# A change to a kernel

A Trainium2 kernel in raw Bass for eight cores. Each change is traced through the code before it is run; then its result is given, and at the end why.

## The inputs

From the reference program:

~~~python
D_MODEL = 2048
BATCH = 1
SEQ = 512
DEPTH = 1
N_MEM = 256
HEAD_DIM = 128
GDN_HEADS = 8
SB_HEADS = 4
MEM_HEADS = 4
GDN_WIDTH = GDN_HEADS * HEAD_DIM
SB_WIDTH = SB_HEADS * HEAD_DIM
MEM_WIDTH = MEM_HEADS * HEAD_DIM
MIX_WIDTH = GDN_WIDTH + SB_WIDTH + MEM_WIDTH
IN_COLS = 4 * GDN_WIDTH + 2 * GDN_HEADS + 3 * SB_WIDTH + MEM_WIDTH
CONV_WIDTH = 4
GDN_CHUNK = 64
SB_BLOCK = 128
PEER_HEADS = 8
PEER_N_KEYS = 128
PEER_N_EXPERTS = PEER_N_KEYS * PEER_N_KEYS
PEER_TOPK = 16
PEER_D_HALF = 128
PEER_D_QUERY = 2 * PEER_D_HALF
PEER_TOKEN_BLOCK = 128
DEEPNORM_ALPHA = (2 * DEPTH) ** 0.25
DEEPNORM_BETA = (8 * DEPTH) ** -0.25
LN_EPS = 1e-5
RMS_EPS = 1e-6
kernel_name = 'hybrid_gdn_stickbreak_mem_peer_deepnorm'
_drawn_inputs = setup_inputs
def setup_inputs(seed: int = 0) -> dict:
    key = jax.random.key(seed)
    ks = jax.random.split(key, 32)
    f32 = jnp.float32
    L = DEPTH
    def nrm(k, shape, scale):
        return jax.random.normal(k, shape, f32) * scale
    def gain(k, shape):
        return 1.0 + 0.02 * jax.random.normal(k, shape, f32)
    def bias(k, shape):
        return 0.02 * jax.random.normal(k, shape, f32)
    dt = jnp.exp(jax.random.uniform(ks[6], (L, GDN_HEADS), f32, math.log(1e-3), math.log(1e-1)))
    return {
        'x': nrm(ks[0], (BATCH, SEQ, D_MODEL), 1.0),
        'mem': nrm(ks[1], (BATCH, N_MEM, D_MODEL), 1.0),
        'ln_emb_w': gain(ks[2], (D_MODEL,)),
        'ln_emb_b': bias(ks[3], (D_MODEL,)),
        'w_in': nrm(ks[4], (L, D_MODEL, IN_COLS), D_MODEL ** -0.5),
        'conv_w': nrm(ks[5], (L, CONV_WIDTH, 3 * GDN_WIDTH), CONV_WIDTH ** -0.5),
        'a_log': jnp.log(jax.random.uniform(ks[7], (L, GDN_HEADS), f32, 1.0, 16.0)),
        'dt_bias': dt + jnp.log(-jnp.expm1(-dt)),
        'gdn_norm_w': gain(ks[8], (L, HEAD_DIM)),
        'sb_norm_w': gain(ks[9], (L, SB_WIDTH)),
        'mem_norm_w': gain(ks[10], (L, MEM_WIDTH)),
        'ln_mem_w': gain(ks[11], (L, D_MODEL)),
        'ln_mem_b': bias(ks[12], (L, D_MODEL)),
        'w_mem_kv': nrm(ks[13], (L, D_MODEL, 2 * MEM_WIDTH), D_MODEL ** -0.5),
        'w_out': nrm(ks[14], (L, MIX_WIDTH, D_MODEL), MIX_WIDTH ** -0.5 * DEEPNORM_BETA),
        'ln1_w': gain(ks[15], (L, D_MODEL)),
        'ln1_b': bias(ks[16], (L, D_MODEL)),
        'peer_wq': nrm(ks[17], (L, D_MODEL, PEER_HEADS * PEER_D_QUERY), D_MODEL ** -0.5),
        'peer_keys1': nrm(ks[18], (L, PEER_N_KEYS, PEER_D_HALF), PEER_D_HALF ** -0.5),
        'peer_keys2': nrm(ks[19], (L, PEER_N_KEYS, PEER_D_HALF), PEER_D_HALF ** -0.5),
        'peer_u': nrm(ks[20], (L, PEER_N_EXPERTS, D_MODEL), D_MODEL ** -0.5),
        'peer_v': nrm(ks[21], (L, PEER_N_EXPERTS, D_MODEL), DEEPNORM_BETA),
        'ln2_w': gain(ks[22], (L, D_MODEL)),
        'ln2_b': bias(ks[23], (L, D_MODEL)),
    }
def setup_inputs(seed=0):
    import zlib
    import numpy as np
    out = dict(_drawn_inputs(seed))
    spreads = {}
    factors = {'gdn_norm_w': 3.017,
     'sb_norm_w': 3.048,
     'mem_norm_w': 2.969,
     'ln2_w': 2.826,
     'ln2_b': 2.879}
    for name, (base, spread) in spreads.items():
        noise = np.random.default_rng([zlib.crc32(name.encode()), seed]).standard_normal(out[name].shape)
        drawn = base * np.exp(spread * noise) if base else spread * noise
        out[name] = __import__('jax').numpy.asarray(drawn.astype(out[name].dtype))
    for name, factor in factors.items():
        out[name] = (out[name] * factor).astype(out[name].dtype)
    return out
~~~

## The kernel

This version passes the check below. Parts that the changes do not touch are left out, as marked.

~~~python
from contextlib import ExitStack, contextmanager
import numpy as np
import concourse.bass as bass
from concourse import mybir
F32 = mybir.dt.float32
F32R = mybir.dt.float32r
U32 = mybir.dt.uint32
ALU = mybir.AluOpType
ACT = mybir.ActivationFunctionType
AX_X = mybir.AxisListType.X
CORES = 8
P = 128
T = 512
OWN = T // CORES
# ... lines 15 to 17 left out
D = 2048
KD = D // P
M = 256
MB = M // P
GH, SH, MH = 8, 4, 4
HEADS = GH + SH + MH
# ... lines 24 to 26 left out
PH, KEYS, TOPK = 8, 128, 16
EXPERTS = KEYS * KEYS
HALVES = P // OWN
PICKS = TOPK // HALVES
STEPS = PH * PICKS
UNIT = 2048
COLS = 512
DB = D // COLS
KQ = UNIT // COLS
LN_EPS, RMS_EPS = 1e-5, 1e-6
ALPHA = 2.0 ** 0.25
SCALE = float(P) ** -0.5
# ... lines 39 to 45 stand in the diff
U_SQ, U_MQ, U_SK, U_SV = range(4)
U_Q, U_K, U_V, U_Z = range(4)
UNITS_MEM, UNITS_ATT, UNITS_GDN, UNITS_OUT, UNITS_Q = 2 * MH, 4 * SH, 4 * GH, DB * HEADS // KQ, 2 * PH
EARLY_HEADS = [*range(GH, HEADS), *range(GH - 1)]
# ... lines 50 to 56 stand in the diff
Q0 = OUT0 + UNITS_OUT
IS_SPLIT = [True] * UNITS_MEM + [u in (U_SK, U_SV) for _ in range(SH) for u in range(4)]
IS_SPLIT += [u in (U_K, U_V) for _ in range(GH) for u in range(4)]
# ... lines 60 to 72 stand in the diff
AHEAD = 31
FILLS = [[6] + [5] * 16 + [5] * 2 + [4] + [3, 4, 3, 4, 3, 4, 3] + [2, 2]] * (GH - 2)
FILLS += [[6] + [5] * 16 + [5] * 2 + [2] + [1] * 7 + [1, 0], [3] + [2] * 2 + [4, 5] * 7 + [4] * 2 + [4] + [3] * 7 + [0]]
SHARED, SHARE = range(2, UNITS_MEM), 1408
PLAIN_START = 6
def over_blocks(tile):
    return tile.unsqueeze(1).to_broadcast([P, TB, tile.shape[-1]])
def over_columns(col):
    return col.unsqueeze(2).to_broadcast([P, TB, P])
def blocks(tile):
    return tile.rearrange("p (b n) -> p b n", b=TB)
def twice(tile):
    return tile.unsqueeze(1).to_broadcast([P, HALVES, OWN])
class Chain:
    def __init__(self, eng, sem):
        self.eng, self.sem, self.n = eng, sem, 0
    def mark(self, ins):
        self.n += 1
        ins.then_inc(self.sem, 1)
    def wait(self):
        self.eng.wait_ge(self.sem, self.n)
# ... lines 94 to 99 left out
        ctx.semaphores = []
# ... lines 101 to 103 left out
def phase_semaphore(nc, ctx, name):
    ctx.semaphores.append(nc.alloc_semaphore(name))
    return ctx.semaphores[-1]
class Core:
    def __init__(self, nc, ctx, dram):
        self.nc, self.dram = nc, dram
        def sb(name, shape, dt=F32):
# ... lines 111 to 116 stand in the diff
        self.tri_ge = sb("tri_ge", [P, P])
        self.half_neg = sb("half_neg", [P, TB + 1])
# ... lines 119 to 146 stand in the diff
        if c < GDN0:
            return self.dram["w_att"][c - ATT0]
        if c < OUT0:
            return self.dram["w_gdn"][c - GDN0]
# ... lines 151 to 162 stand in the diff
    def wait_loaded(self, eng, c):
# ... lines 164 to 178 stand in the diff
    def split_lo(self, eng, c):
        hi, lo = self.parts(c)
        eng.wait_ge(self.s_hi, ORDER[c] + 1)
        cols = slice(0, SHARE if c in SHARED else UNIT)
        eng.tensor_tensor(lo[:, cols], self.slot(c)[:, cols], hi[:, cols].bitcast(F32), ALU.subtract).then_inc(self.s_lo, PIECES)
    def split_piece(self, eng, c, i):
        hi, lo = self.parts(c)
        cols = slice(i * PIECE, (i + 1) * PIECE)
        if i == 0:
            eng.wait_ge(self.s_hi, ORDER[c] + 1)
        eng.tensor_tensor(lo[:, cols], self.slot(c)[:, cols], hi[:, cols].bitcast(F32), ALU.subtract).then_inc(self.s_lo, 1)
    def split_rest(self, eng, c):
        hi, lo = self.parts(c)
        eng.wait_ge(self.s_hi, ORDER[c] + 1)
        eng.tensor_tensor(lo[:, SHARE:], self.slot(c)[:, SHARE:], hi[:, SHARE:].bitcast(F32), ALU.subtract).then_inc(self.s_rest, 1)
    def wait_split(self, eng, c):
        eng.wait_ge(self.s_lo, PIECES * (ORDER[c] + 1))
        if c in SHARED:
            eng.wait_ge(self.s_rest, SHARED.index(c) + 1)
    def project_split(self, pe, out, c, hi, lo, part=(0, SPLIT_MM)):
        w_hi, w_lo = self.parts(c)
        for m in range(*part):
# ... lines 201 to 206 left out
            if m == SPLIT_MM - 1:
                mm.then_inc(self.s_split_used, 1)
    def project_plain(self, pe, out, c, x, part=(0, PLAIN_MM)):
        for k in range(*part):
# ... lines 211 to 213 left out
            if k == PLAIN_MM - 1:
                mm.then_inc(self.s_plain_used, 1)
def constants(core):
    nc = core.nc
    with phase(nc) as ctx:
# ... lines 219 to 221 left out
        def _(pool):
# ... lines 223 to 239 left out
class LayerNorm:
# ... lines 241 to 243 left out
        self.core, self.slots = core, slots
# ... lines 245 to 254 left out
    def variance(self, dve, chain, n, rows=P):
        m = n % self.slots
        chain.link(dve.bn_aggr(self.mean_var[0:rows, m, :], self.stats[0:rows, m, :, :]))
        dve.tensor_scalar(self.var[0:rows, m, :], self.mean_var[0:rows, m, 1:2], LN_EPS, None, ALU.add).then_inc(self.s_var, 1)
    def power(self, pool, n, rows=P):
        m = n % self.slots
        pool.wait_ge(self.s_var, n + 1)
        pool.tensor_tensor(self.rstd[0:rows, m, :], self.var[0:rows, m, :], self.core.half_neg[0:rows, 0:1], ALU.pow).then_inc(self.s_rstd, 1)
    def shift_of(self, dve, n, rows=P):
        m = n % self.slots
        dve.wait_ge(self.s_rstd, n + 1)
        dve.scalar_tensor_tensor(out=self.shift[0:rows, m, :], in0=self.mean_var[0:rows, m, 0:1], scalar=-1.0,
                                 in1=self.rstd[0:rows, m, :], op0=ALU.mult, op1=ALU.mult).then_inc(self.s_shift, 1)
    def scale(self, act, n, out, x, rows=P):
        m = n % self.slots
        act.wait_ge(self.s_shift, n + 1)
        act.activation(out, x, ACT.Identity, scale=self.rstd[0:rows, m, :], bias=self.shift[0:rows, m, :]).then_inc(self.s_scaled, 1)
    def center(self, dve, out, x, weight, rows=P):
        dve.scalar_tensor_tensor(out=out, in0=x, scalar=self.mean_var[0:rows, 0, 0:1], in1=weight,
                                 op0=ALU.subtract, op1=ALU.mult).then_inc(self.s_scaled, 1)
    def finish(self, dve, n, x, bias, signal, rows=P):
# ... lines 276 to 278 left out
    def weigh(self, eng, n, x, weight):
        eng.wait_ge(self.s_scaled, n + 1)
        eng.tensor_tensor(x, x, weight, ALU.mult).then_inc(self.s_weighed, 1)
    def add_bias(self, eng, n, x, bias, signal):
        eng.wait_ge(self.s_weighed, n + 1)
        eng.tensor_tensor(x, x, bias, ALU.add).then_inc(signal, 1)
def embed(core):
    nc, dram = core.nc, core.dram
    tiles = [("mem", b) for b in range(MB)] + [("x", b) for b in range(TB)]
    OWN_TILE = len(tiles) - 1
    SLOTS, BANKS = 3, 4
    with phase(nc) as ctx:
        def sb(name, shape, dt=F32):
            return ctx.enter_context(nc.sbuf_tensor(name, shape, dt))
        def sem(name):
            return phase_semaphore(nc, ctx, "embed_" + name)
        mem_hi, mem_lo = sb("mem_hi", [P, KD, M], F32R), sb("mem_lo", [P, KD, M], F32R)
        rows = [core.raw[:, EARLY, :], core.raw[:, EARLY + 3, :], core.h1[:, :]]
# ... lines 297 to 303 left out
        s_row, s_kept = [sem(f"rows_loaded{r}") for r in range(SLOTS)], sem("own_rows_kept")
        s_normed, s_turned, s_t_hi, s_t_lo = sem("rows_normed"), sem("rows_turned"), sem("turned_hi"), sem("turned_lo")
# ... lines 306 to 314 left out
        def _(sp):
            def load_rows(n):
                kind, b = tiles[n]
                sp.dma_start(row(n), dram[kind][b * P:(b + 1) * P, :]).then_inc(s_row[n % SLOTS], 16)
            def load_params(tile, name, signal):
                sp.dma_start(tile, dram[name].partition_broadcast(P)).then_inc(signal, 16)
            sp.dma_start(mem_weight_row, dram["ln_mem_w"].unsqueeze(0)).then_inc(s_mem_weight, 16)
# ... lines 322 to 324 left out
            sp.dma_start(real[:, :], dram["real_rows"]).then_inc(s_real, 16)
# ... lines 326 to 330 left out
            sp.wait_ge(s_normed, MB)
            load_params(bias, "ln_emb_b", s_bias)
            for n in range(SLOTS, len(tiles)):
                sp.wait_ge(s_turned, 4 * (n - SLOTS + 1))
# ... lines 335 to 346 left out
        def _(pool):
# ... lines 348 to 361 left out
        def _(pe):
# ... lines 363 to 391 left out
        def slots(n, q):
            kind, b = tiles[n]
            hi, lo = (core.act_hi, core.act_lo) if kind == "x" else (mem_hi, mem_lo)
            return [a[:, 4 * q:4 * q + 4, b * P:(b + 1) * P] for a in (hi, lo)]
        @block.scalar
        def _(act):
# ... lines 398 to 425 left out
        def _(dve):
# ... lines 427 to 433 left out
            def low_parts(n):
                for q in range(4):
                    u = 4 * n + q
                    dve.wait_ge(s_t_hi, u + 1)
                    hi, lo = slots(n, q)
# ... lines 439 to 477 left out
def attention(core):
    nc, dram = core.nc, core.dram
    bank = core.bank
    with phase(nc) as ctx:
        def sb(name, shape, dt=F32):
            return ctx.enter_context(nc.sbuf_tensor(name, shape, dt))
        def sem(name):
            return phase_semaphore(nc, ctx, "attention_" + name)
# ... lines 486 to 493 left out
        before, not_before = sb("before", [P, OWN]), sb("not_before", [P, OWN])
# ... lines 495 to 524 left out
        def _(sp):
# ... lines 526 to 531 left out
        def _(pe):
# ... lines 533 to 617 left out
        def _(act):
            act.preload_act_table_set("natural_log_exp_and_others")
            def copied(c, dst, src, signal, scale=1.0):
                act.wait_ge(core.s_split_used if IS_SPLIT[c] else core.s_plain_used, ORDER[c] + 1)
                act.activation(dst, src, ACT.Copy, scale=scale).then_inc(signal, 1)
            def take_turned(s):
                act.wait_ge(s_svt, s + 1)
                act.activation(svt[:, :, :], blocks(SVT_PS), ACT.Copy).then_inc(s_svt_sb, 1)
                act.wait_ge(s_probt, s + 1)
                act.activation(prob_t[:, :, :], PROBT_PS, ACT.Copy).then_inc(s_probt_sb, 1)
# ... lines 628 to 630 left out
            act.activation(wg_parts[:, :, 0, :], wg[:, :, :], ACT.Copy).then_inc(s_g_split, 1)
            for s in range(SH):
# ... lines 633 to 638 left out
                act.activation(z[:, :, :], Z_PS, ACT.Copy).then_inc(s_z_sb, 1)
# ... lines 640 to 644 left out
                act.activation(mvt[:, :, :], MVT_PS.rearrange("p (b n) -> p b n", b=MB), ACT.Copy).then_inc(s_mvt_sb, 1)
# ... lines 646 to 654 left out
        def _(dve):
            def norm(s):
# ... lines 657 to 667 left out
                dve.tensor_tensor(o[:, :, :], o[:, :, :], rstd[:, :].unsqueeze(2).to_broadcast([OWN, 2, P]), ALU.mult).then_inc(s_on, 1)
            def weigh(s):
                dve.wait_ge(s_turned, s + 1)
                for kind, head in ((MEM, GH + SH + s), (STICK, GH + s)):
                    hi, lo = core.o_parts[:, head, 0, :], core.o_parts[:, head, 1, :]
                    w = norm_w[:, 2 * s + kind:2 * s + kind + 1]
                    dve.tensor_scalar(hi, OT_PS[:, kind, :], w, None, ALU.mult).then_inc(s_ot, 1)
# ... lines 675 to 702 left out
        def _(pool):
# ... lines 704 to 707 left out
            pool.tensor_tensor(before[:, :], core.tri_le[:, P - OWN:P], core.ident[:, P - OWN:P], ALU.subtract).then_inc(s_const, 1)
            pool.wait_ge(s_const, 1)
            pool.tensor_scalar(not_before[:, :], before[:, :], 1e30, -1e30, ALU.mult, ALU.add).then_inc(s_const, 1)
            pool.wait_ge(s_const, 2)
            core.split_lo(pool, unit(0, U_SV))
            for s in range(SH):
# ... lines 714 to 716 left out
                pool.tensor_tensor(soft[:, LAST, :], soft[:, LAST, :], before[:, :], ALU.mult).then_inc(s_masked, 1)
# ... lines 718 to 722 left out
def delta_net(core):
    nc, dram = core.nc, core.dram
    bank = core.bank
    Q, K, V, Z = U_Q, U_K, U_V, U_Z
    with phase(nc) as ctx:
        def sb(name, shape, dt=F32):
            return ctx.enter_context(nc.sbuf_tensor(name, shape, dt))
        def sem(name):
            return phase_semaphore(nc, ctx, "delta_" + name)
# ... lines 732 to 762 left out
        s_conv, s_tanh, s_y = ([sem(f"{n}_{x}") for x in "qkvz"] for n in ("conv", "tanh", "silu"))
# ... lines 764 to 771 left out
        s_v_mm, s_v, s_s_mm, s_s = sem("v_new_mm"), sem("v_new_ready"), sem("state_mm"), sem("state_ready")
        s_o_mm, s_o, s_o_sq, s_ms, s_rstd, s_on, s_o_turned, s_ot = (
            sem("o_" + n) for n in ("mm", "scaled", "square_sums", "mean_squares", "rstd", "normed", "turned", "gated"))
        s_rows, s_mixed, s_partial = sem("own_rows_loaded"), sem("columns_mixed"), sem("partial_added")
        block = ctx.enter_context(nc.Block())
        def unit(h, u):
# ... lines 778 to 784 stand in the diff
        def kind(k):
            return gate_cols[:, :, k, :].rearrange("p h b -> p b h")
        def per_head(row):
            return row.unsqueeze(1).to_broadcast([P, TB, GH])
        def quarter(tile, n, half):
            return tile[0:P // 2, n * P + half * (P // 2):n * P + (half + 1) * (P // 2)]
        def quarters(tile, half):
            return tile[0:P // 2, :].rearrange("p (b a n) -> p b a n", b=TB, a=2)[:, :, half, :]
        y_k, y_v = y_kv[:, 0, :], y_kv[:, 1, :]
        in_own = slice(FIRST_OWN, T)
        PRE = {Q: pre_q[:, :], K: pre_kv[:, 0, :], V: pre_kv[:, 1, :], Z: pre_z[:, :]}
        Y = {Q: y_q[:, :], K: y_k, V: y_v, Z: y_z[:, :]}
# ... lines 797 to 800 left out
        def load_runs(eng, h):
            rows = dram["run_rows"].rearrange("(b h) p -> h b p", h=GH)[h]
            eng.dma_start(log_run[:, :].rearrange("p (b n) -> p b n", b=TB), rows.partition_broadcast(P)).then_inc(s_log_run, 16)
        @block.sync
        def _(sp):
            sp.dma_start(dt_bias[:, :], dram["dt_bias"].partition_broadcast(P)).then_inc(s_g_in, 16)
            sp.dma_start(a_log[:, :], dram["a_log"].partition_broadcast(P)).then_inc(s_g_in, 16)
            sp.dma_start(conv_w[:, :, :, :].rearrange("p h c k -> p (h c k)"), dram["conv_w"]).then_inc(s_params, 16)
            sp.dma_start(norm_w[:, :], dram["gdn_norm_w"]).then_inc(s_params, 16)
            sp.dma_start(core.h1[0:OWN, :], dram["h_kept"]).then_inc(s_rows, 16)
            sp.wait_ge(s_run_rows, 1)
# ... lines 812 to 823 stand in the diff
            def broadcast_betas(h):
                pe.wait_ge(s_beta_row, h + 1)
                pe.matmul(bank[:, 3, :], core.ones[:, :], beta_row[:, :, :], start=True, stop=True).then_inc(s_beta_b, 1)
            def turn_keys(h):
# ... lines 828 to 830 left out
                for n in range(TB):
                    mm = pe.transpose(chunk(bank[:, 6, :], n), chunk(y_k, n), core.ident[:, :])
# ... lines 833 to 836 left out
            def project(h, u, part=None):
                if part is None or part[0] == 0:
                    before = {Q: (V, h), K: (Z, h), V: (Q, h + 1), Z: (K, h + 1)}[u]
                    if before[1]:
                        pe.wait_ge(s_copied[before[0]], before[1])
# ... lines 842 to 854 left out
            def mix(n):
                b, term = MIX[n]
                d, i = divmod(b, len(EARLY_HEADS))
                c, place = OUT0 + b // KQ, b % KQ
# ... lines 859 to 873 left out
                if place == KQ - 1 and term != 0:
                    mm.then_inc(core.s_plain_used if term is None else core.s_split_used, 1)
# ... lines 876 to 890 left out
            def turn_outputs(h):
                pe.wait_ge(s_on, h + 1)
                pe.transpose(OT_PS, o[:, :], core.ident[0:OWN, 0:OWN]).then_inc(s_o_turned, 1)
            def turn(h):
                more = h + 1 < GH
                places = iter(FILLS[h])
# ... lines 897 to 943 left out
                for n in range(TB):
# ... lines 945 to 956 left out
                    pe.wait_ge(s_v, TB * h + n + 1)
# ... lines 958 to 979 left out
            flat = glog[:, :, :].rearrange("p b h -> p (b h)")
            pe.matmul(bank[0:TB * GH, 2, 0:P], flat, core.tri_le[:, :], start=True, stop=True).then_inc(s_g_sums, 1)
# ... lines 982 to 997 left out
        def _(act):
# ... lines 999 to 1085 left out
        def _(dve):
            chain = Chain(dve, s_chain)
            def conv(h, x, some):
                if some[0] == 0:
                    dve.wait_ge(s_copied[x], h + 1)
                for tap in some:
                    src, w = PRE[x][:, tap:tap + WIDE[x]], conv_w[:, h, x, tap:tap + 1]
                    if tap == 0:
                        ins = dve.tensor_scalar(Y[x], src, w, None, ALU.mult)
                    else:
                        ins = dve.scalar_tensor_tensor(out=Y[x], in0=src, scalar=w, in1=Y[x], op0=ALU.mult, op1=ALU.add)
# ... lines 1097 to 1137 left out
            def apply_gate(h):
# ... lines 1139 to 1142 left out
                else:
                    hi, lo = core.o_parts[:, h, 0, :], core.o_parts[:, h, 1, :]
# ... lines 1145 to 1154 left out
            def turn(h):
# ... lines 1156 to 1231 left out
                for n in range(TB):
                    dve.wait_ge(s_v_mm, TB * h + n + 1)
                    dve.tensor_copy(chunk(v_new, n), chunk(bank[:, 7, :], n)).then_inc(s_v, 1)
# ... lines 1235 to 1257 left out
            def add_partial(d):
# ... lines 1259 to 1262 left out
                else:
                    dve.wait_ge(core.s_split_used, ORDER[OUT0 + EARLY_BLOCKS // KQ - 1] + 1)
# ... lines 1265 to 1267 left out
            def link(ins):
                g_links[0] += 1
                ins.then_inc(s_g_dve, 1)
# ... lines 1271 to 1321 left out
        def _(pool):
# ... lines 1323 to 1362 left out
            power(GH - 1)
def project_queries(core, pe, h1_t, h, some):
    for k in some:
        i, j = divmod(k, KD // 2)
# ... lines 1367 to 1374 stand in the diff
    nc, dram, h1 = core.nc, core.dram, core.h1
    bank = core.bank
    with phase(nc) as ctx:
        def sb(name, shape, dt=F32):
            return ctx.enter_context(nc.sbuf_tensor(name, shape, dt))
        def sem(name):
            return phase_semaphore(nc, ctx, "mix_out_" + name)
        ln_w, ln_b = core.ln1_params()
        ln = LayerNorm(core, ctx, "ln1", 1)
        s_chain, s_mixed, s_normed = (sem(n) for n in ("dve_chain", "columns_mixed", "h1_normed"))
        s_turned, s_kept = sem("h1_turned"), sem("h1_t_copied")
        block = ctx.enter_context(nc.Block())
        QUARTER_KD = KD // DB
        last_unit = Q0 - 1
        def cols(tile, d):
            return tile[:, d * COLS:(d + 1) * COLS]
# ... lines 1391 to 1402 stand in the diff
            for d in range(DB):
                mm = pe.matmul(bank[:, OUT_BANK[d], :], core.o_last[:, :, :].rearrange("p a n -> p (a n)"),
                               cols(core.slot(last_unit), d), start=False, stop=True)
                mm.then_inc(s_mixed if d < DB - 1 else core.s_plain_used, 1)
            for d in range(DB):
                pe.wait_ge(s_normed, d + 1)
                for j in range(QUARTER_KD):
                    k = QUARTER_KD * d + j
                    mm = pe.transpose(bank[:, 4 + d, j * P:(j + 1) * P], h1[:, k * P:(k + 1) * P], core.ident[:, :])
# ... lines 1412 to 1415 left out
            pe.wait_ge(s_kept, DB)
            project_queries(core, pe, h1_t, 0, range(KD - QUARTER_KD, KD))
        @block.scalar
        def _(act):
            for d in range(DB):
                act.wait_ge(s_turned, d + 1)
                act.activation(h1_t[:, QUARTER_KD * d:QUARTER_KD * (d + 1), :],
                               bank[:, 4 + d, :].rearrange("p (k n) -> p k n", k=QUARTER_KD), ACT.Copy).then_inc(s_kept, 1)
        @block.vector
        def _(dve):
            chain = Chain(dve, s_chain)
            for d in range(DB):
                if d < DB - 1:
                    dve.wait_ge(s_mixed, d + 1)
                else:
                    dve.wait_ge(core.s_plain_used, ORDER[last_unit] + 1)
# ... lines 1432 to 1435 left out
            for some in (range(DB // 2), range(DB // 2, DB)):
                for d in some:
                    ln.center(dve, cols(h1, d), bank[:, OUT_BANK[d], :], cols(ln_w, d))
                dve.wait_ge(ln.s_rstd, 1)
                for d in some:
                    ln.finish(dve, d, cols(h1, d), cols(ln_b, d), s_normed)
        @block.gpsimd
        def _(pool):
            ln.power(pool, 0)
# ... lines 1445 to 1459 stand in the diff
        rank_i, rank = sb("rank_i", [P, 2, TOPK], U32), sb("rank", [P, 2, TOPK])
        hit, chosen = sb("hit", [P, 2, C]), sb("chosen", [P, 2, TOPK])
# ... lines 1462 to 1473 stand in the diff
        s_folded, s_normed, s_iota = sem("halves_folded"), sem("out_normed"), sem("iota_made")
# ... lines 1475 to 1486 stand in the diff
                sp.wait_ge(s_normed, d + 1)
                sp.dma_start(dram["out"][:, d * COLS:(d + 1) * COLS], cols(out_rows, d)).then_inc(core.s_out, 16)
            sp.wait_ge(core.s_out, 16 * DB)
# ... lines 1490 to 1547 stand in the diff
            def top16(x, spare, val, idx, n):
                for b in range(n):
                    chain.mark(dve.max(val[:, b, 0:8], x[:, b, :]))
                chain.wait()
                for b in range(n):
                    chain.mark(dve.max_index(idx[:, b, 0:8], val[:, b, 0:8], x[:, b, :]))
                    chain.mark(dve.match_replace(spare[:, b, :], val[:, b, 0:8], x[:, b, :], NEG))
                chain.wait()
                for b in range(n):
                    chain.mark(dve.max(val[:, b, 8:16], spare[:, b, :]))
                chain.wait()
                for b in range(n):
                    chain.mark(dve.max_index(idx[:, b, 8:16], val[:, b, 8:16], spare[:, b, :]))
                chain.wait()
# ... lines 1562 to 1569 stand in the diff
                dve.wait_ge(s_read, h + 1)
                top16(cand, cand_left, top, pos, 1)
                chain.mark(dve.tensor_scalar(rank_i[:, 0, :], pos[:, 0, :], 4, None, ALU.logical_shift_right))
                chain.mark(dve.tensor_scalar(rank_i[:, 1, :], pos[:, 0, :], TOPK - 1, None, ALU.bitwise_and))
                dve.tensor_tensor(gate[:, :], top[:, 0, :], top[:, 0, 0:1].to_broadcast([P, TOPK]), ALU.subtract).then_inc(s_shifted, 1)
                chain.wait()
                chain.link(dve.tensor_copy(rank[:, :, :], rank_i[:, :, :]))
                chain.link(dve.tensor_tensor(hits, rank[:, :, :].unsqueeze(3).to_broadcast(pair),
                                             iota[:, :].unsqueeze(1).unsqueeze(1).to_broadcast(pair), ALU.is_equal))
                chain.link(dve.tensor_tensor(hits, hits, best_f[:, :, :].unsqueeze(2).to_broadcast(pair), ALU.mult))
                chain.link(dve.tensor_reduce(chosen[:, :, :], hits, AX_X, ALU.add))
                here = slice(PICKS * h, PICKS * (h + 1))
                for half in range(HALVES):
                    rows, mine = slice(half * OWN, (half + 1) * OWN), slice(half * PICKS, (half + 1) * PICKS)
                    dve.scalar_tensor_tensor(out=expert[rows, here], in0=chosen[rows, 0, mine], scalar=float(KEYS), in1=chosen[rows, 1, mine],
                                             op0=ALU.mult, op1=ALU.add).then_inc(s_expert, 1)
                dve.wait_ge(s_exp, h + 1)
                chain.link(dve.reciprocal(inv[:, :], total[:, :]))
                for half in range(HALVES):
                    rows, mine = slice(half * OWN, (half + 1) * OWN), slice(half * PICKS, (half + 1) * PICKS)
# ... lines 1590 to 1596 stand in the diff
                here = slice(GROUP * g, GROUP * (g + 1))
                dve.wait_ge(s_gelu, g + 1)
                dve.wait_ge(s_gates, HALVES * (GROUP * g // PICKS + 1))
                dve.tensor_tensor(weights[:, here], dots[:, here], gates[:, here], ALU.mult).then_inc(s_weights, 1)
            def accumulate(e):
                dve.wait_ge(s_v[e % V_SLOTS], 16 * (e // V_SLOTS + 1))
# ... lines 1603 to 1609 stand in the diff
                    dot(i)
                if i >= LAG:
                    if (i - LAG) % GROUP == 0:
                        weigh((i - LAG) // GROUP)
                    accumulate(i - LAG)
# ... lines 1615 to 1619 left out
            dve.tensor_scalar(acc[:, :], h1[:, :], first_half[:, :], None, ALU.mult).then_inc(s_acc, 1)
            for h in range(PH):
# ... lines 1622 to 1625 left out
            for i in range(STEPS, STEPS + LAG):
                step(i)
            for d in range(DB):
# ... lines 1629 to 1633 left out
            for d in range(DB):
                ln.center(dve, cols(out_rows, d), bank[0:OWN, 4 + d, :], cols(ln_w, d), OWN)
            dve.wait_ge(ln.s_rstd, 1)
            for d in range(DB):
# ... lines 1638 to 1646 stand in the diff
                if i < STEPS:
                    if i % PICKS == 0:
# ... lines 1649 to 1660 stand in the diff
        core = Core(nc, ctx, dram)
        constants(core)
        with ExitStack() as act_ctx:
            core.open_activations(act_ctx)
            with ExitStack() as mem_ctx:
                core.open_memory(mem_ctx)
                embed(core)
# ... lines 1668 to 1674 stand in the diff
def kernel(**inputs):
    import concourse.bacc as bacc
    from concourse.bass_utils import run_bass_kernel_spmd
    a = {k: np.asarray(v) for k, v in inputs.items()}
    def by_column_block(w):
        n = w.shape[1] // P
        return w.reshape(KD, P, n, P).transpose(2, 1, 0, 3).reshape(n, P, UNIT)
    def by_head_block(w):
        w = w.reshape(HEADS, P, DB, COLS)
        early = w[EARLY_HEADS].transpose(2, 0, 1, 3).reshape(EARLY_BLOCKS // KQ, KQ, P, COLS)
        return np.concatenate([early.transpose(0, 2, 1, 3).reshape(-1, P, UNIT), w[GH - 1].reshape(1, P, UNIT)])
# ... lines 1686 to 1692 left out
    shared = {
# ... lines 1694 to 1701 left out
        "att_norm_w": np.stack([a["mem_norm_w"][0].reshape(MH, P), a["sb_norm_w"][0].reshape(SH, P)],
                               axis=1).reshape(MH + SH, P).T,
# ... lines 1704 to 1713 left out
    for core in range(CORES):
# ... lines 1715 to 1721 left out
    dram = {name[3:]: nc.dram_tensor(name, v.shape, F32, kind="ExternalInput").ap() for name, v in maps[0].items()}
    dram["h_kept"] = nc.dram_tensor("h_kept", (OWN, D), F32).ap()
    dram["run_rows"] = nc.dram_tensor("run_rows", (TB * GH, P), F32).ap()
    dram["out"] = nc.dram_tensor("out", (OWN, D), F32, kind="ExternalOutput").ap()
# ... lines 1726 to 1728 left out
~~~

## The check

Each version is built for the chip and then run in the instruction-level simulator with its race detector on. The run must end, and the outputs must be finite and agree with the reference within bounds. A version can fail by a data race, a semaphore race, a deadlock, NaN or inf, wrong values, a read of memory that it has not written, or a refusal by the build. The simulator fills memory that was never written with NaN and refuses most reads of bytes that still belong to an earlier tile. The race detector takes semaphore waits and drains, with what follows from them, as order. Queue order serves between TensorE's matmuls and transposes, except in the row-tile case below; on another engine it does not order a compute instruction's write after an earlier compute instruction's read, whatever the distance. It also counts as data races, when nothing orders them, two engines on one PSUM bank and 32-partition quadrant, reads included; two matmuls from different row tiles of one tiling mode into one bank and quadrant; and two Pool instructions in which different Q7 cores both read or both write the same 16 partitions, the cores being counted from each operand's start partition. A wait on an engine's compute instruction covers its earlier compute instructions. Most reads of SBUF or PSUM bytes last written under another tensor's name are refused, padding included.

## Change 1, to the kernel above

~~~diff
--- before.py
+++ after.py
@@ -39,7 +39,8 @@
 NEG = -3.0e38
 RAW = 6
 EARLY = RAW - 4
-LATE_RAW = 5
+HI_SLOT, LO_SLOT, PART_SLOT = RAW, RAW + 4, RAW + 8
+SLOTS = RAW + 12
 G_RUN, G_BETA_HALF, G_NEG_BETA, G_BETA_EXP, G_TO_END, G_TOTAL = range(6)
 G_KINDS = 6
 U_MK, U_MV = range(2)
@@ -50,7 +51,7 @@
 EARLY_BLOCKS = DB * len(EARLY_HEADS)
 GATES_BANK = 6
 OUT_BANK = (2, 3, 0, 1)
-QUERY_BANK, SCORE_BANK = OUT_BANK[0], (0, 3)
+QUERY_BANK, SCORE_BANK = ((2, 3), (0, 1)), 4
 ATT0 = UNITS_MEM
 GDN0 = ATT0 + UNITS_ATT
 OUT0 = GDN0 + UNITS_GDN
@@ -60,13 +61,19 @@
 PLAIN_MIX = (1, 2)
 IS_SPLIT += [i not in PLAIN_MIX for i in range(UNITS_OUT - 1)] + [False] * (1 + UNITS_Q)
 UNITS = len(IS_SPLIT)
+MIX_SPLIT = [c for c in range(OUT0, Q0 - 1) if IS_SPLIT[c]]
 ORDER = [sum(x == IS_SPLIT[c] for x in IS_SPLIT[:c]) for c in range(UNITS)]
-SLOT = [c % (EARLY if c < UNITS_MEM else RAW) for c in range(Q0 + RAW)]
-SLOT += [RAW + n for n in range(LATE_RAW)]
-SLOT += [SLOT[c - RAW - LATE_RAW] for c in range(len(SLOT), UNITS)]
+SLOT = [c % (EARLY if c < UNITS_MEM else RAW) for c in range(OUT0 + RAW)]
+SLOT += [LO_SLOT + i for i in range(4)]
+SLOT += [SLOT[OUT0 + i] for i in range(UNITS_OUT - RAW - 4)]
+LATER = [SLOT[OUT0 + i] for i in range(RAW + 4, UNITS_OUT)]
+SLOT += [PART_SLOT + 2, PART_SLOT + 3] + [LO_SLOT + i for i in range(4)]
+SLOT += [LATER[0], LATER[1], HI_SLOT, LATER[2], HI_SLOT + 1, LATER[3], HI_SLOT + 2, LATER[4], HI_SLOT + 3, LATER[5]]
+LN1_SLOT = PART_SLOT
+assert len(SLOT) == UNITS
 EARLIER = [[b for b in range(c) if SLOT[b] == SLOT[c]] for c in range(UNITS)]
 SPLIT_MM, PLAIN_MM = 3 * KD, KD
-MIX_SLOTS = KD * T // UNIT
+HI_RING = 4
 MIX = [(b, term) for b in range(EARLY_BLOCKS) for term in (range(2) if IS_SPLIT[OUT0 + b // KQ] else (None,))]
 PIECES = 4
 PIECE = UNIT // PIECES
@@ -111,6 +118,9 @@
             return ctx.enter_context(nc.sbuf_tensor(name, shape, dt))
         def sem(name):
             return ctx.enter_context(nc.semaphore(name))
+        def over(name, other, shape, dt=F32, other_shape=None, other_dt=F32R):
+            place = -(-nc.sbuf_base // 32) * 32
+            return sb(name, shape, dt), nc.alloc_sbuf_tensor_at(other, other_shape or shape, other_dt, offset=place)
         self.ident = sb("ident", [P, P])
         self.ones = sb("ones", [P, P])
         self.tri_le = sb("tri_le", [P, P])
@@ -119,28 +129,29 @@
         self.both = sb("both", [P, P])
         self.o_last = sb("o_last", [P, HALVES, OWN])
         self.h1 = sb("h1", [P, D])
-        self.raw = sb("w_raw", [P, RAW, UNIT])
+        self.raw, self.mix_lo = over("w_raw", "w_lo_in_place", [P, RAW, UNIT])
         self.bank = ctx.enter_context(nc.psum_tensor("bank", [P, 8, 512], F32))
-        self.s_loaded = [sem(f"w_loaded{r}") for r in range(RAW + LATE_RAW)]
+        self.act_hi, self.act_hi_raw = over("act_hi", "act_hi_raw", [P, KD, T], F32R, [P, 4, UNIT], F32)
+        self.act_lo, self.act_lo_raw = over("act_lo", "act_lo_raw", [P, KD, T], F32R, [P, 4, UNIT], F32)
+        self.w_hi, self.w_hi_raw = over("w_hi", "w_hi_raw", [P, 2, UNIT], F32R, [P, 2, UNIT], F32)
+        self.w_lo, self.w_lo_raw = over("w_lo", "w_lo_raw", [P, 2, UNIT], F32R, [P, 2, UNIT], F32)
+        self.slots = [a[:, j, :] for a, n in ((self.raw, RAW), (self.act_hi_raw, 4), (self.act_lo_raw, 4), (self.w_hi_raw, 2), (self.w_lo_raw, 2))
+                      for j in range(n)]
+        self.s_loaded = [sem(f"w_loaded{r}") for r in range(SLOTS)]
         self.s_hi, self.s_lo, self.s_rest = sem("w_hi_done"), sem("w_lo_done"), sem("w_lo_rest_done")
         self.s_split_used, self.s_plain_used = sem("w_split_used"), sem("w_plain_used")
         self.s_ln1, self.s_out = sem("ln1_params_loaded"), sem("out_written")
     def open_activations(self, ctx):
         def sb(name, shape, dt=F32):
             return ctx.enter_context(self.nc.sbuf_tensor(name, shape, dt))
-        self.act_hi, self.act_lo = sb("act_hi", [P, KD, T], F32R), sb("act_lo", [P, KD, T], F32R)
         self.act_own = sb("act_own", [P, KD, PAD + OWN])
         self.o_parts = sb("o_parts", [P, HEADS, 2, OWN], F32R)
-        self.w_hi, self.w_lo = (sb(n, [P, 2, UNIT], F32R) for n in ("w_hi", "w_lo"))
     def open_memory(self, ctx):
         self.mk, self.mv = (ctx.enter_context(self.nc.sbuf_tensor(n, [P, MH, M], F32)) for n in ("mk", "mv"))
-    def open_late_slots(self, ctx):
-        self.late_raw = ctx.enter_context(self.nc.sbuf_tensor("late_raw", [P, LATE_RAW, UNIT], F32))
     def slot(self, c):
-        n = SLOT[c]
-        return self.raw[:, n, :] if n < RAW else self.late_raw[:, n - RAW, :]
+        return self.slots[SLOT[c]]
     def ln1_params(self):
-        return [self.slot(Q0 + 2 + i) for i in range(2)]
+        return [self.slots[LN1_SLOT + i] for i in range(2)]
     def source(self, c):
         if c < ATT0:
             return self.dram["w_mem_kv"][c]
@@ -151,12 +162,20 @@
         if c < Q0:
             return self.dram["w_out"][c - OUT0]
         return self.dram["peer_wq"][c - Q0]
+    def wait_used(self, eng, c):
+        eng.wait_ge(self.s_split_used if IS_SPLIT[c] else self.s_plain_used, ORDER[c] + 1)
     def wait_slot(self, sp, c):
-        before = EARLIER[c][-1:]
-        if before and IS_SPLIT[before[0]]:
+        before, n = EARLIER[c][-1:], SLOT[c]
+        if before and IS_SPLIT[before[0]] and before[0] <= OUT0:
             self.wait_split(sp, before[0])
         elif before:
-            sp.wait_ge(self.s_plain_used, ORDER[before[0]] + 1)
+            self.wait_used(sp, before[0])
+        elif n >= PART_SLOT:
+            self.wait_used(sp, OUT0)
+        elif n >= LO_SLOT:
+            sp.wait_ge(self.s_split_used, ORDER[OUT0])
+        elif n >= HI_SLOT:
+            self.wait_used(sp, MIX_SPLIT[len(MIX_SPLIT) - HI_RING + n - HI_SLOT])
     def load_unit(self, sp, c):
         self.wait_slot(sp, c)
         sp.dma_start(self.slot(c), self.source(c)).then_inc(self.s_loaded[SLOT[c]], 16)
@@ -164,15 +183,16 @@
         eng.wait_ge(self.s_loaded[SLOT[c]], 16 * (len(EARLIER[c]) + 1))
     def parts(self, c):
         if OUT0 < c < Q0:
-            j = (ORDER[c] - ORDER[OUT0] - 1) % MIX_SLOTS
-            flat = (a[:, :, :].rearrange("p k t -> p (k t)") for a in (self.act_hi, self.act_lo))
-            return [a[:, j * UNIT:(j + 1) * UNIT] for a in flat]
+            j, n = (ORDER[c] - ORDER[OUT0] - 1) % HI_RING, SLOT[c]
+            hi, lo = (a[:, :, :].rearrange("p k t -> p (k t)") for a in (self.act_hi, self.act_lo))
+            lo = self.mix_lo[:, n, :] if n < RAW else lo[:, (n - LO_SLOT) * UNIT:(n - LO_SLOT + 1) * UNIT]
+            return hi[:, j * UNIT:(j + 1) * UNIT], lo
         return self.w_hi[:, ORDER[c] % 2, :], self.w_lo[:, ORDER[c] % 2, :]
     def split_hi(self, act, c):
         n = ORDER[c]
         self.wait_loaded(act, c)
         if OUT0 < c < Q0:
-            act.wait_ge(self.s_split_used, max(ORDER[OUT0], n + 1 - MIX_SLOTS))
+            act.wait_ge(self.s_split_used, max(ORDER[OUT0], n + 1 - HI_RING))
         elif n >= 2:
             act.wait_ge(self.s_split_used, n - 1)
         act.activation(self.parts(c)[0], self.slot(c), ACT.Copy).then_inc(self.s_hi, 1)
@@ -778,7 +798,6 @@
             return GDN0 + 4 * h + u
         def later(h, u):
             return unit(h + 2, u) if h + 2 < GH else MIX_SPLIT[(K, V).index(u)]
-        MIX_SPLIT = [c for c in range(OUT0, Q0 - 1) if IS_SPLIT[c]]
         EARLY_HI = 4
         def chunk(tile, n):
             return tile[:, n * P:(n + 1) * P]
@@ -812,12 +831,12 @@
             sp.dma_start(dram["run_rows"], run_rows).then_inc(s_run_kept, 16)
             sp.wait_ge(s_run_kept, 16)
             load_runs(sp, 0)
-            for c in range(GDN0 + RAW, Q0 + 2):
+            for c in range(GDN0 + RAW, OUT0 + RAW + 7):
                 core.load_unit(sp, c)
-            for i, (tile, name) in enumerate(zip(core.ln1_params(), ("ln1_w", "ln1_b"))):
-                core.wait_slot(sp, Q0 + 2 + i)
+            core.wait_used(sp, OUT0)
+            for tile, name in zip(core.ln1_params(), ("ln1_w", "ln1_b")):
                 sp.dma_start(tile, dram[name].partition_broadcast(P)).then_inc(core.s_ln1, 16)
-            for c in range(Q0 + 4, Q0 + RAW - 1):
+            for c in [Q0, Q0 + 1, *range(OUT0 + RAW + 7, Q0), *range(Q0 + 2, UNITS - 1)]:
                 core.load_unit(sp, c)
         @block.tensor
         def _(pe):
@@ -1367,8 +1386,9 @@
         c = Q0 + 2 * h + i
         if j == 0:
             core.wait_loaded(pe, c)
-        mm = pe.matmul(core.bank[:, QUERY_BANK, 0:2 * P], h1_t[:, k, :], core.slot(c)[:, j * 2 * P:(j + 1) * 2 * P],
-                       start=(k == 0), stop=(k == KD - 1))
+        for u in range(2):
+            mm = pe.matmul(core.bank[:, QUERY_BANK[h % 2][u], 0:OWN], core.slot(c)[:, (2 * j + u) * P:(2 * j + u + 1) * P], h1_t[:, k, 0:OWN],
+                           start=(k == 0), stop=(k == KD - 1))
         if j == KD // 2 - 1:
             mm.then_inc(core.s_plain_used, 1)
 def mix_out(core, h1_t, keys, s_keys):
@@ -1391,12 +1411,7 @@
         @block.sync
         def _(sp):
             sp.dma_start(keys[:, :, :], dram["peer_keys"].rearrange("p (s k) -> p s k", s=2)).then_inc(s_keys, 16)
-            for c in range(Q0 + RAW, Q0 + RAW + LATE_RAW):
-                core.load_unit(sp, c)
-            core.load_unit(sp, Q0 + RAW - 1)
-            sp.wait_ge(s_normed, DB)
-            for c in range(Q0 + 2, Q0 + 4):
-                core.load_unit(sp, c)
+            core.load_unit(sp, UNITS - 1)
         @block.tensor
         def _(pe):
             core.wait_loaded(pe, last_unit)
@@ -1445,15 +1460,15 @@
 def experts(core, h1_t, keys, s_keys):
     nc, dram, h1 = core.nc, core.dram, core.h1
     bank = core.bank
-    U_SLOTS, V_SLOTS, V_LATE, LAG, GROUP = 5, 5, 4, 5, 4
+    U_SLOTS, V_SLOTS, V_LATE, LAG, GROUP = 9, 9, 4, 5, 4
     C = TOPK * TOPK
     with phase(nc) as ctx:
         def sb(name, shape, dt=F32):
             return ctx.enter_context(nc.sbuf_tensor(name, shape, dt))
         def sem(name):
             return phase_semaphore(nc, ctx, "experts_" + name)
-        q, q_t = sb("q", [P, 2, P]), sb("q_t", [P, 2, P])
-        score, left = sb("score", [P, 2, KEYS]), sb("left", [P, 2, KEYS])
+        q_t = sb("q_t", [P, 2, HALVES, OWN])
+        left = sb("left", [P, 2, KEYS])
         best, best_i, best_f = sb("best", [P, 2, TOPK]), sb("best_i", [P, 2, TOPK], U32), sb("best_f", [P, 2, TOPK])
         cand, cand_left = sb("cand", [P, 1, C]), sb("cand_left", [P, 1, C])
         top, pos = sb("top", [P, 1, TOPK]), sb("pos", [P, 1, TOPK], U32)
@@ -1462,12 +1477,15 @@
         gate, total, inv = sb("gate", [P, TOPK]), sb("gate_total", [P, 1]), sb("gate_inv", [P, 1])
         expert, gates = sb("expert", [P, STEPS], U32), sb("gates", [P, STEPS])
         dots, weights = sb("dots", [P, STEPS]), sb("weights", [P, STEPS])
-        u_rows, v_rows, acc = sb("u_rows", [P, U_SLOTS, D]), sb("v_rows", [P, V_SLOTS, D]), sb("acc", [P, D])
+        rows, acc = sb("rows", [P, 2, D]), sb("acc", [P, D])
         first_half, iota = sb("first_half", [P, 1]), sb("iota", [P, TOPK])
-        ln_w, ln_b = core.raw[0:OWN, 0, :], core.raw[0:OWN, 1, :]
+        U_PLACES = [(core.slots[LN1_SLOT + i], Q0) for i in range(2)] + [(core.slot(Q0 + i), Q0 + i) for i in range(2)]
+        U_PLACES += [(rows[:, i, :], None) for i in range(2)] + [(core.slot(Q0 + i), Q0 + i) for i in range(2, 5)]
+        V_PLACES = [(core.slot(Q0 + i), Q0 + i) for i in range(5, 14)]
+        ln_w, ln_b = (core.slot(Q0 + i)[0:OWN, :] for i in (14, 15))
         ln = LayerNorm(core, ctx, "ln2", 1)
         s_params, s_chain, s_const = sem("ln2_params_loaded"), sem("dve_chain"), sem("constants")
-        s_q, s_q_turned, s_q_t, s_score_mm, s_score, s_read = sem("q_copied"), sem("q_turned"), sem("q_t_copied"), sem("score_mm"), sem("score_copied"), sem("score_read")
+        s_q_t, s_score_mm, s_read = sem("q_t_copied"), sem("score_mm"), sem("score_read")
         s_shifted, s_exp, s_expert, s_gates = sem("top_shifted"), sem("top_exp"), sem("experts_chosen"), sem("gates_ready")
         s_u, s_v = [sem(f"u_rows{r}") for r in range(U_SLOTS)], [sem(f"v_rows{r}") for r in range(V_SLOTS)]
         s_dot, s_gelu, s_weights, s_acc = sem("dots"), sem("gelu"), sem("weights"), sem("accumulated")
@@ -1475,12 +1493,13 @@
         block = ctx.enter_context(nc.Block())
         def cols(tile, d):
             return tile[:, d * COLS:(d + 1) * COLS]
-        out_rows = v_rows[0:OWN, 0, :]
+        def scores(h):
+            here = slice(h % 2 * 2 * KEYS, (h % 2 + 1) * 2 * KEYS)
+            return bank[:, SCORE_BANK + h // 2, here].rearrange("p (u k) -> p u k", u=2)
+        out_rows = V_PLACES[0][0][0:OWN, :]
         @block.sync
         def _(sp):
-            for c in range(Q0 + RAW + LATE_RAW, UNITS):
-                core.load_unit(sp, c)
-            sp.wait_ge(core.s_plain_used, ORDER[UNITS - 1] + 1)
+            core.wait_used(sp, UNITS - 1)
             for tile, name in ((ln_w, "ln2_w"), (ln_b, "ln2_b")):
                 sp.dma_start(tile, dram[name].partition_broadcast(OWN)).then_inc(s_params, 16)
             for d in range(DB):
@@ -1490,58 +1509,58 @@
         @block.tensor
         def _(pe):
             for h in range(PH):
+                if h >= 2:
+                    pe.wait_ge(s_q_t, h - 1)
                 if h:
-                    pe.wait_ge(s_q, h)
                     project_queries(core, pe, h1_t, h, range(KD))
-                pe.wait_ge(s_q, h + 1)
-                for u in range(2):
-                    mm = pe.transpose(bank[:, 1, u * P:(u + 1) * P], q[:, u, :], core.ident[:, :])
-                mm.then_inc(s_q_turned, 1)
-                if h >= 2:
-                    pe.wait_ge(s_score, h - 1)
                 pe.wait_ge(s_q_t, h + 1)
                 if h == 0:
                     pe.wait_ge(s_keys, 16)
                 for u in range(2):
-                    mm = pe.matmul(bank[:, SCORE_BANK[h % 2], u * KEYS:(u + 1) * KEYS], q_t[:, u, :], keys[:, u, :], start=True, stop=True)
+                    mm = pe.matmul(scores(h)[:, u, :], q_t[:, u, :, :].rearrange("p a n -> p (a n)"), keys[:, u, :], start=True, stop=True)
                 mm.then_inc(s_score_mm, 1)
+            pe.wait_ge(s_read, PH)
             for d in range(DB):
                 pe.wait_ge(s_acc, STEPS + 1 + d)
                 pe.matmul(bank[0:OWN, 4 + d, :], core.both[:, 0:OWN], cols(acc, d), start=True, stop=True).then_inc(s_folded, 1)
         @block.scalar
         def _(act):
             def queries(h):
-                act.wait_ge(core.s_plain_used, ORDER[Q0 + 2 * h + 1] + 1)
-                act.activation(q[:, :, :].rearrange("p s n -> p (s n)"), bank[:, QUERY_BANK, 0:2 * P], ACT.Copy).then_inc(s_q, 1)
-                act.wait_ge(s_q_turned, h + 1)
-                act.activation(q_t[:, :, :].rearrange("p s n -> p (s n)"), bank[:, 1, 0:2 * P], ACT.Copy).then_inc(s_q_t, 1)
-            def scores(h):
-                act.wait_ge(s_score_mm, h + 1)
-                if h:
-                    act.wait_ge(s_read, h)
-                act.activation(score[:, :, :].rearrange("p s k -> p (s k)"), bank[:, SCORE_BANK[h % 2], 0:2 * KEYS], ACT.Copy).then_inc(s_score, 1)
+                core.wait_used(act, Q0 + 2 * h + 1)
+                for u in range(2):
+                    q = bank[:, QUERY_BANK[h % 2][u], 0:OWN].unsqueeze(1).to_broadcast([P, HALVES, OWN])
+                    ins = act.activation(q_t[:, u, :, :], q, ACT.Copy)
+                ins.then_inc(s_q_t, 1)
             def exps(h):
                 act.wait_ge(s_shifted, h + 1)
                 act.activation(gate[:, :], gate[:, :], ACT.Exp, accum_out=total[:, :]).then_inc(s_exp, 1)
-            def gelus(h):
-                for g in range(PICKS // GROUP * h, PICKS // GROUP * (h + 1)):
-                    act.wait_ge(s_dot, GROUP * (g + 1))
-                    here = slice(GROUP * g, GROUP * (g + 1))
-                    act.activation(dots[:, here], dots[:, here], ACT.Gelu).then_inc(s_gelu, 1)
+            def gelu(g):
+                act.wait_ge(s_dot, GROUP * (g + 1))
+                here = slice(GROUP * g, GROUP * (g + 1))
+                act.activation(dots[:, here], dots[:, here], ACT.Gelu).then_inc(s_gelu, 1)
+            GROUPS = PICKS // GROUP
             queries(0)
-            scores(0)
             act.preload_act_table_set("exp_and_others")
-            for h in range(PH):
-                if h + 1 < PH:
-                    queries(h + 1)
-                    scores(h + 1)
+            queries(1)
+            exps(0)
+            queries(2)
+            exps(1)
+            act.preload_act_table_set("gelu_and_others")
+            queries(3)
+            gelu(0)
+            queries(4)
+            queries(5)
+            gelu(1)
+            queries(6)
+            queries(7)
+            for h in range(2, PH):
+                act.preload_act_table_set("exp_and_others")
                 exps(h)
-                if h:
-                    act.preload_act_table_set("gelu_and_others")
-                    gelus(h - 1)
-                    if h + 1 < PH:
-                        act.preload_act_table_set("exp_and_others")
-            gelus(PH - 1)
+                act.preload_act_table_set("gelu_and_others")
+                for g in range(GROUPS * (h - 1), GROUPS * h):
+                    gelu(g)
+            for g in range(GROUPS * (PH - 1), GROUPS * PH):
+                gelu(g)
         @block.vector
         def _(dve):
             chain = Chain(dve, s_chain)
@@ -1562,8 +1581,8 @@
             pair = [P, 2, TOPK, TOPK]
             hits = hit[:, :, :].rearrange("p s (k a) -> p s k a", a=TOPK)
             def route(h):
-                dve.wait_ge(s_score, h + 1)
-                top16(score, left, best, best_i, 2)
+                dve.wait_ge(s_score_mm, h + 1)
+                top16(scores(h), left, best, best_i, 2)
                 chain.mark(dve.tensor_copy(best_f[:, :, :], best_i[:, :, :]))
                 dve.tensor_tensor(cand[:, 0, :].rearrange("p (k a) -> p k a", a=TOPK), best[:, 0, :].unsqueeze(2).to_broadcast([P, TOPK, TOPK]),
                                   best[:, 1, :].unsqueeze(1).to_broadcast([P, TOPK, TOPK]), ALU.add).then_inc(s_read, 1)
@@ -1590,7 +1609,7 @@
                     dve.tensor_scalar(gates[rows, here], gate[rows, mine], inv[rows, :], None, ALU.mult).then_inc(s_gates, 1)
             def dot(e):
                 dve.wait_ge(s_u[e % U_SLOTS], 16 * (e // U_SLOTS + 1))
-                x = u_rows[:, e % U_SLOTS, :]
+                x = U_PLACES[e % U_SLOTS][0]
                 dve.scalar_tensor_tensor(out=x, in0=x, scalar=1.0, in1=h1[:, :], op0=ALU.mult, op1=ALU.mult,
                                          accum_out=dots[:, e:e + 1]).then_inc(s_dot, 1)
             def weigh(g):
@@ -1603,7 +1622,7 @@
                 dve.wait_ge(s_weights, e // GROUP + 1)
                 dve.wait_ge(s_acc, e + 1)
                 for some in [slice(0, D)] if e < STEPS - 1 else [slice(d * COLS, (d + 1) * COLS) for d in range(DB)]:
-                    dve.scalar_tensor_tensor(out=acc[:, some], in0=v_rows[:, e % V_SLOTS, some], scalar=weights[:, e:e + 1], in1=acc[:, some],
+                    dve.scalar_tensor_tensor(out=acc[:, some], in0=V_PLACES[e % V_SLOTS][0][:, some], scalar=weights[:, e:e + 1], in1=acc[:, some],
                                              op0=ALU.mult, op1=ALU.add).then_inc(s_acc, 1)
             def step(i):
                 if i < STEPS:
@@ -1638,9 +1657,12 @@
                 ln.finish(dve, d, cols(out_rows, d), cols(ln_b, d), s_normed, OWN)
         @block.gpsimd
         def _(pool):
-            def gather(table, e, rows, slots, landed):
-                pool.indirect_dma_start(rows[:, e % slots, :], None, dram[table],
-                                        bass.IndirectOffsetOnAxis(ap=expert[:, e:e + 1], axis=0)).then_inc(landed[e % slots], 16)
+            def gather(table, e, places, landed):
+                tile, c = places[e % len(places)]
+                if e < len(places) and c is not None:
+                    core.wait_used(pool, c)
+                pool.indirect_dma_start(tile, None, dram[table],
+                                        bass.IndirectOffsetOnAxis(ap=expert[:, e:e + 1], axis=0)).then_inc(landed[e % len(places)], 16)
             pool.iota(iota[:, :], pattern=[[1, TOPK]], base=0, channel_multiplier=0,
                       allow_small_or_imprecise_dtypes=True).then_inc(s_iota, 1)
             for i in range(STEPS + V_LATE):
@@ -1649,12 +1671,12 @@
                         pool.wait_ge(s_expert, HALVES * (i // PICKS + 1))
                     if i >= U_SLOTS:
                         pool.wait_ge(s_dot, i - U_SLOTS + 1)
-                    gather("peer_u", i, u_rows, U_SLOTS, s_u)
+                    gather("peer_u", i, U_PLACES, s_u)
                 if i >= V_LATE:
                     e = i - V_LATE
                     if e >= V_SLOTS:
                         pool.wait_ge(s_acc, e - V_SLOTS + 2)
-                    gather("peer_v", e, v_rows, V_SLOTS, s_v)
+                    gather("peer_v", e, V_PLACES, s_v)
             ln.power(pool, 0, OWN)
 def build(nc, dram, stop=99):
     with ExitStack() as ctx:
@@ -1668,7 +1690,6 @@
                 attention(core)
             delta_net(core)
         h1_t = ctx.enter_context(nc.sbuf_tensor("h1_t", [P, KD, P], F32))
-        core.open_late_slots(ctx)
         keys, s_keys = ctx.enter_context(nc.sbuf_tensor("keys", [P, 2, KEYS], F32)), ctx.enter_context(nc.semaphore("keys_loaded"))
         mix_out(core, h1_t, keys, s_keys)
         experts(core, h1_t, keys, s_keys)
~~~

### Trace

**Step 1, the hunks.**
- Constants: `HI_SLOT, LO_SLOT, PART_SLOT` = 6, 10, 14, `SLOTS` = 18. Query banks become (2,3) and (0,1); `SCORE_BANK` becomes 4.
- `SLOT` is rewritten, `MIX_SPLIT` made global, and `HI_RING` = 4 replaces `MIX_SLOTS`.
- `Core`: `act_hi`, `act_lo`, `w_hi`, `w_lo` become permanent, each with an alias through `over`. `w_raw` gets the alias `mix_lo`. `late_raw` goes.
- `wait_used`, `wait_slot`: new first-use waits. `parts`: the low part of a mix unit lies over its own slot.
- `delta_net` sync queue: new load order, with the ln1 rows after `OUT0` is used.
- `project_queries`: two transposed matmuls per k, 64 columns each.
- `mix_out`: one load remains.
- `experts`: the copies `q` and `score` go, scores are read from PSUM, the ACT order is new, and row buffers are placed in weight slots.

**Step 2, slot table.** ATT0 = 8, GDN0 = 24, OUT0 = 56, Q0 = 72, UNITS = 88.
Units 56..61 take slots 2,3,4,5,0,1; 62..65 take 10..13; 66..71 take 2,3,4,5,0,1. Units 72,73 take 16,17; 74..77 take 10..13; 78..87 take 2,3,6,4,7,5,8,0,9,1. The assert counts 88.

**Step 3, is `act_hi` free when units load into slots 6..9?** `MIX_SPLIT` is 56, 59..70, 13 entries. Ring index j is (c−59)%4, so 67..70 are the last users of j = 0..3. The wait picks `MIX_SPLIT[9 + n − HI_SLOT]`, which is 67, 68, 69, 70. They match. Before the change `MIX_SLOTS` was 16·512/2048 = 4, so the hi ring has not shrunk.

**Step 4, can a low part be overwritten early?** Unit 59 lies in slot 5 and its low part is in place. Unit 69 takes slot 5, and since 59 > OUT0, `self.wait_used(sp, before[0])` waits for its matmuls. Unit 66 follows 56 in slot 2; the low part of 56 is in `w_lo`, so `wait_split` is enough. ACT's read of the raw row precedes the in-place subtract by `eng.wait_ge(self.s_hi, ORDER[c] + 1)`. The names agree: DMA and the first read use `w_raw`, the write and PE read use `mix_lo`.

**Step 5, slots 10..13 and 14..17.** For 62..65, `sp.wait_ge(s_split_used, ORDER[OUT0])` waits for 32, all split projections of the earlier phases. The earlier mix code opened `act_hi`/`act_lo` on the same count. Slots 14..17 wait for 33, the end of `OUT0`, last user of `w_hi` and `w_lo`. ln1 gets 14,15; units 72,73 get 16,17. No overlap.

**Step 6, does the sync queue lock up?** Its order is 62..65, 66..68, ln1, 72, 73, 69, 70, 71, 74..86. Unit 69 needs 59 used, 70 needs 60, 71 needs 61: all are consumed before 69. Units 74..86 need at most 70 used, within `delta_net`. Unit 87 needs 71 used, which `mix_out` signals with its last d. No cycle.

**Step 7, space.** 96 KiB becomes permanent, but attention and delta already held it. In experts, 40 KiB of `late_raw`, 64 KiB of row buffers and 2 KiB of copies leave, a fall of about 10 KiB. Where `sbuf_tensor` aligns its start is not printed.

**Step 8, query projection.** Weights `slot(c)[:, (2j+u)*P:...]` are 128×128 and the moving `h1_t[:, k, 0:OWN]` is 128×64, giving q transposed. u=0 and u=1 lie in separate banks, so each `start` clears only its own group. In `mix_out` head 0 goes to banks 2 and 3. DVE runs center(0), center(1) before finish(0), so `s_normed` ≥ 1 covers both banks' reads, while centers 2 and 3 read banks 0 and 1. The place of the first three projection quarters is left out; they need h1_t, which follows `s_normed`.

**Step 9, query banks and `q_t` in experts.** Head 2 rewrites banks 2,3 after `s_q_t` ≥ 1, ACT's read of head 0. Head 1 writes 0,1, and only after ACT has read 2,3, since PE passed `s_q_t` ≥ 1 before head 0's scores. Is `q_t` overwritten early? ACT's queries(1) waits for unit 75's matmuls, which PE issues after the head-0 score matmuls; a wait on an engine's compute instruction covers its earlier compute instructions. Ordered.

**Step 10, the score banks.** `scores(h)` is `bank[:, SCORE_BANK + h // 2, here]`: head 0 is bank 4 columns 0..255, head 1 is bank 4 columns 256..511, both over 128 partitions. The removed waits are `pe.wait_ge(s_score, h - 1)` and ACT's copies; earlier heads 0 and 1 sat in banks 0 and 3.
DVE's route(0) passes `dve.wait_ge(s_score_mm, 1)` and then `top16(scores(0), ...)` runs max, max_index and match_replace on bank 4, ending in `s_read`.
PE, trip h=1: no wait at `if h >= 2`, project head 1, then `pe.wait_ge(s_q_t, 2)`, then matmuls into bank 4. Does `s_q_t` = 2 imply that DVE has finished reading? ACT runs queries(0), queries(1), and only then exps(0), the first ACT wait on DVE. So it does not. PE's only wait on `s_read` is `pe.wait_ge(s_read, PH)` after the loop.
Disjoint columns do not help: the Trainium skill's PSUM page says two engines in one bank and quadrant collide even at disjoint columns. Heads 2/3, 4/5 and 6/7 share banks likewise.

**Step 11, row buffers.** U 0..8 and V 0..8 use distinct slots, each first gather waiting on `core.wait_used(pool, c)`. V8 needs unit 85, head 6, which needs queries(4), after gelu(0); gelu(0) needs dots 0..3 only. No cycle shows. ln2 rows wait for unit 87. DVE's loop lines 1622–1625 are left out, but could order step 10 only by delaying route(0) until both score matmuls.

**Step 12, weighing.** The slot reuse holds at each printed wait. The fault is PE's score write for an odd head against DVE's read of the even head in the same bank, unordered on the printed lines, first between heads 0 and 1. The forecast is a data race by PSUM bank.

Verdict before the run: it fails with a data race (chance of passing: 9 in 100).

### Result

The version failed with a data race.

~~~text
PsumBankConflict: PSUM bank conflict (core 0): PE WRITE(bank) and the earlier DVE READ(bank) both use PSUM bank 4, partitions 0-31, and nothing orders them: the earlier instruction is DVE instruction #850 and engine PE is only synchronized with DVE instructions through #844.
Prior Instruction I-6998 : DVE MatchReplace out=[dt.float32@left_set+128:[[256, 128], [1, 128]]] in=[dt.float32@best_set+16:[[32, 128], [1, 8]], dt.float32@bank_set+2176:[[4096, 128], [1, 128]]] imm_value=-3e+38  update:S[experts_dve_chain]++1
Current Instruction I-6661 :  PE Matmult wait:S[experts_q_t_copied]>=2 out=[dt.float32@bank_set+2304:[[4096, 128], [1, 128]]] in=[dt.float32@keys_set:[[256, 128], [1, 128]], dt.float32@q_t_set:[[256, 128], [1, 128]]] start_tensor_calc=True stop_tensor_calc=True tile_size=(128, 128) tile_position=(0, 0) 
~~~

## Trying a fix

Step 10 found this. Offset 2304 is bank 4, column 256: head 1's scores, sent at `experts_q_t_copied` 2. Offset 2176 is column 128: #850, head 0's `match_replace`, beyond #844. A repair needs separate banks for neighbouring heads, and at each reuse an order after DVE's read, such as a wait on `s_read`.

~~~diff
--- before.py
+++ after.py
@@ -1495,6 +1495,5 @@
             return tile[:, d * COLS:(d + 1) * COLS]
         def scores(h):
-            here = slice(h % 2 * 2 * KEYS, (h % 2 + 1) * 2 * KEYS)
-            return bank[:, SCORE_BANK + h // 2, here].rearrange("p (u k) -> p u k", u=2)
+            return bank[:, SCORE_BANK + h % 4, 0:2 * KEYS].rearrange("p (u k) -> p u k", u=2)
         out_rows = V_PLACES[0][0][0:OWN, :]
         @block.sync
@@ -1517,4 +1516,6 @@
                 if h == 0:
                     pe.wait_ge(s_keys, 16)
+                if h >= 4:
+                    pe.wait_ge(s_read, h - 3)
                 for u in range(2):
                     mm = pe.matmul(scores(h)[:, u, :], q_t[:, u, :, :].rearrange("p a n -> p (a n)"), keys[:, u, :], start=True, stop=True)
~~~

Heads 0 to 3 get banks 4 to 7 alone; head h from 4 on waits until DVE has read head h - 4. The new risk is a deadlock. V7 and V8 need head 6 projected, hence `s_read` 2, which the expert wait before U8 already implies. queries(7) needs `s_read` 3, which route(2) gives before it needs exps(2). DVE's omitted loop likely permits this; a hidden later fault remains possible. Chance of passing: 83 in 100.

The patched version passed the check.

The run confirms the new bank map and the wait on `s_read`; the patched version was not run on a chip. The patch cures the fault, giving up scores more than four heads ahead of DVE. The try's "A repair needs separate banks for neighbouring heads" is false: they may share one if DVE's first read waits for both writes. Its forecast guessed at DVE's left-out loop. No hunk was tested alone.

## Why change 1 failed

The rule is on the Trainium skill's PSUM page: two engines in one bank and quadrant at once collide, even at disjoint columns. Before the change ACT copied scores to SBUF, scores alternated between banks 0 and 3, and PE waited on `s_score`.

A chip would be harmed if the accesses overlap: the PSUM page measures `PSUM_COLLISION` and wrong data in colliding reads. Whether these two accesses overlap in time on a chip was not measured.

The trace in hindsight. The forecast was right, and step 10 decided it. Two side remarks are false. Step 5, "all split projections of the earlier phases": of the 32, 16 are the K and V units of `delta_net` itself (8 memory, 8 attention, 16 here). Step 11, "each first gather waiting on `core.wait_used(pool, c)`": 16 of 18 do; the two places in `rows` carry `None`. Neither touches the finding. Step 11's doubt about the left-out DVE loop is settled by the message: route(0) was not held back. Step 7's alignment was not printed, and step 8's unprinted projection quarters rested on left-out lines; the patched version keeps that placement and load order, so in the simulator they hold.

To carry over. When a copy out of PSUM is removed so that another engine reads the bank directly, list which outputs share each bank and 32-partition quadrant and check that the writer of the next one waits for that reader, or the reader for every writer; disjoint columns do not separate engines.
